# A change to a kernel

A Trainium2 kernel in Tile. Each change is traced through the code before it is run; then its result is given, and at the end why.

## The inputs

From the reference program:

~~~python
D_MODEL = 1024
BATCH = 1
SEQ = 2048
DEPTH = 1
CHUNK = 64
D_S5 = D_MODEL // 2
D_RWKV = D_MODEL - D_S5
S5_GROUP = 16
S5_GROUPS = D_S5 // S5_GROUP
S5_STATE = 64
RWKV_HEAD = 64
RWKV_HEADS = D_RWKV // RWKV_HEAD
W_RANK = 64
A_RANK = 64
G_RANK = 128
N_RW_COLS = 3 * D_RWKV + W_RANK + A_RANK + G_RANK
N_PROJ = D_S5 + N_RW_COLS
D_FF = 4 * D_MODEL
RMS_EPS = 1e-6
GN_EPS = 64e-5
DT_MIN = 1e-3
DT_MAX = 1e-1
kernel_name = "hymba_s5_rwkv7_sandwich_block"
_first_inputs = setup_inputs
_narrow_inputs = setup_inputs
~~~

The reference program's inputs, by name, type and shape:

~~~text
x: float32 [1, 2048, 1024]
g_pre_mix: float32 [1, 1024]
w_in: float32 [1, 1024, 2304]
s5_lam_re: float32 [1, 32, 64]
s5_lam_im: float32 [1, 32, 64]
s5_log_dt: float32 [1, 32]
s5_b_re: float32 [1, 32, 64, 16]
s5_b_im: float32 [1, 32, 64, 16]
s5_c_re: float32 [1, 32, 16, 64]
s5_c_im: float32 [1, 32, 16, 64]
s5_d: float32 [1, 512]
s5_w_glu: float32 [1, 512, 512]
s5_b_glu: float32 [1, 512]
rw_mu: float32 [1, 1792]
rw_w0: float32 [1, 512]
rw_w_up: float32 [1, 64, 512]
rw_a0: float32 [1, 512]
rw_a_up: float32 [1, 64, 512]
rw_g_up: float32 [1, 128, 512]
rw_k_k: float32 [1, 512]
rw_k_a: float32 [1, 512]
rw_r_k: float32 [1, 8, 64]
rw_gn_w: float32 [1, 512]
rw_gn_b: float32 [1, 512]
w_out: float32 [1, 1024, 1024]
g_post_mix: float32 [1, 1024]
g_pre_mlp: float32 [1, 1024]
w_ff_up: float32 [1, 1024, 4096]
w_ff_down: float32 [1, 4096, 1024]
g_post_mlp: float32 [1, 1024]
~~~

## The kernel

This version passes the check below. Parts that the changes do not touch are left out, as marked.

~~~python
import collections
import heapq
import math
from contextlib import ExitStack
import numpy as np
import concourse.bass as bass
import concourse.tile as tile
from concourse import mybir
F32 = mybir.dt.float32
F32R = mybir.dt.float32r
I32 = mybir.dt.int32
AF = mybir.ActivationFunctionType
# ... lines 13 to 16 left out
SEQ, DM, DFF = 2048, 1024, 4096
BLK = 512
# ... lines 19 to 30 left out
NPAR = _o
# ... lines 32 to 44 left out
def constants():
    c = np.zeros((128, NCON), np.float32)
    p = np.arange(128)
    def put(n, v):
        o, w = CO[n]
        c[:, o:o + w] = v
# ... lines 51 to 71 left out
class Engine:
    def __init__(self, chip, name, eng):
        self.chip, self.name, self.eng = chip, name, eng
    def __getattr__(self, op):
        def f(*args, **kw):
# ... lines 77 to 80 left out
            for k, v in kw.items():
                if isinstance(v, bass.AP):
                    (outs if k in ("out", "accum_out") else ins).append(v)
            if self.chip.peek is not None:
                self.chip.peek.append((self.name, outs, ins))
                return
            getattr(self.eng, op)(*args, **kw)
            self.chip.count(self.name, op, outs, ins, kw)
        return f
class Chip:
    def __init__(self, nc):
        self.nc, self.peek = nc, None
        self.free, self.ready, self.used = collections.defaultdict(float), {}, {}
        for n in ("tensor", "vector", "scalar", "gpsimd", "sync"):
# ... lines 95 to 100 stand in the diff
        if e == "tensor":
# ... lines 102 to 108 stand in the diff
            two = psum or op not in ("tensor_scalar", "tensor_copy", "memset")
            return 66 + (1.04 if two else 0.53) * n
        if e == "scalar":
            return (50 if psum else 93) + 0.835 * n + 90 * isinstance(kw.get("bias", kw.get("scale")), bass.AP)
        if e == "gpsimd":
            return 150.0 * n if kw.get("op") == ALU.pow else 70 + 2.26 * n
        return 470
    TICK, WARM = 10240 / 3, 3060
    def warm(self, t):
        return self.cols[int(t / self.TICK) - 1] >= self.WARM
    def needy(self, margin):
        t = self.free["tensor"]
        k = int(t / self.TICK)
        need = (self.WARM - self.cols[k]) * (0.42 if self.cols[k - 1] >= self.WARM else 0.84)
# ... lines 123 to 142 left out
    def count(self, e, op, outs, ins, kw):
# ... lines 144 to 156 left out
        end = self.pe(t, d, op, outs, ins, kw) if e == "tensor" else t + d
        self.free[e] = end
        if e == "sync":
            n = outs[0].nbytes
            self.dma = max(self.dma, t + 1150) + (n() if callable(n) else n) / 357
            end = self.dma + 780
# ... lines 163 to 167 left out
        if e != "sync":
            self.last = max(self.last, end)
# ... lines 170 to 174 left out
OFFSETS = {'s5_tables': -42, 's5_params': -636, 'norms': 352, 'inputs': -39, 'finals': 189, 'rwouts': -897, 'substitutes': -68, 'dense': -786, 'posts': -468, 'hns': 688, 's5_lane': 899, 'chains': -22, 'zfirst': 166, 'inverses': 214, 's5_setup': 208, 'toks': 77, 'gramss': -173}
class K:
    def __init__(self, tc, a, out):
        self.tc, self.nc, self.a, self.out = tc, Chip(tc.nc), a, out
        self.ctx = ExitStack()
        self.eq, self.done, self.closed, self.slots = [], {}, set(), {}
        self.kept = [[self.w_loads(), 0.0, 5.3, None], [self.w_splits(), 0.0, 5.6, None]]
# ... lines 182 to 188 stand in the diff
            for e in self.eq:
                busy |= e[3] | e[4]
# ... lines 191 to 197 stand in the diff
        self.reuse(x, pool, ring, bufs)
        live.add(x.name)
        n = 1
        for d in shape[1:]:
            n *= d
        x = x[0:shape[0], 0:n]
        if len(shape) == 3:
            x = x.rearrange("p (a b) -> p a b", b=shape[2])
        return x
    def take(self, *shape):
        try:
            next(self.tt(*shape))
# ... lines 210 to 212 left out
    def close(self, *xs):
        for x in xs:
            self.closed.add(x.name)
    def t(self, pool, shape, tag, dt=F32, bufs=None):
        kw = {} if bufs is None else {"bufs": bufs}
        x = pool.tile(list(shape), dt, tag=tag, name=tag, **kw)
        self.reuse(x, pool, tag, bufs or pool.bufs)
        return x
# ... lines 221 to 225 left out
    def setup(self):
        nc, a = self.nc, self.a
        self.cp = self.pool("const")
        self.wp = self.pool("w", 3)
        self.ap = self.pool("act", 8)
        self.dr = self.pool("dram", space=DRAM)
# ... lines 232 to 236 left out
        par = self.t(self.cp, [128, NPAR], "par")
        self.par = lambda n, j=0: par[:, PCOL[n] + j:PCOL[n] + j + 1]
        self.parw = lambda n, w: par[:, PCOL[n]:PCOL[n] + w]
        self.loads = [(con, a["con"]), (par, a["par"])]
        self.rstd2 = self.t(self.cp, [128, 16], "rstd2")
        self.hT = self.t(self.dr, [DM, SEQ], "hT")
        self.yT = self.t(self.dr, [512, SEQ], "yT")
# ... lines 244 to 249 stand in the diff
        self.s5c = self.t(self.dr, [16, 128, 2, 256], "s5c")
        self.s5k = self.t(self.cp, [128, 7, 32], "s5k")
        self.s5d = self.t(self.cp, [16, 32], "s5d")
    def derived(self):
        nc, a = self.nc, self.a
        d = self.t(self.cp, [128, 40], "der")
        self.der = {}
        o, steps = 0, []
        for n, src, w, m, b in (("omu", "mu", 14, -1.0, 1.0), ("w0h", "w0", 4, 0.5, 0.0), ("a0h", "a0", 4, 0.5, 0.0),
                                ("kah", "ka", 4, 0.5, 0.0), ("ka1", "ka", 4, -0.5, 1.0), ("bgh", "bglu", 4, 0.5, 0.0)):
            self.der[n] = d[:, o:o + w]
            steps.append((self.der[n], self.parw(src, w), m, b))
            o += w
        raws = []
        for n in ("wa_up", "g_up"):
            raw = self.t(self.ep, [128, BLK], "xc_", bufs=2).rearrange("p (a b) -> p a b", b=128)
# ... lines 266 to 286 left out
    def later(self, f, flag=None, first=False):
# ... lines 288 to 295 left out
    def need(self, *flags):
        for flag in flags:
            if flag not in self.done or self.done[flag] > self.now:
                yield flag
    def fire(self, *flags):
        for flag in flags:
            self.done[flag] = self.nc.last
    def bank(self, tag, shape=(128, BLK), flag=None):
        ring, pool, n = self.banks[tag]
        while len(ring) == n and not self.done.get(ring[0], 1e12) <= self.now:
            yield ring[0]
        if len(ring) == n:
            ring.popleft()
        ring.append(flag)
        return self.t(pool, shape, tag)
# ... lines 311 to 314 left out
        for i, (f, flag, e, ins, outs, own, soon) in enumerate(self.eq):
# ... lines 316 to 330 left out
    def merge(self, streams):
# ... lines 332 to 334 left out
        while any(x not in self.kept for x in h) or self.eq:
# ... lines 336 to 340 left out
            if e and (x is None or e[0] <= x[1]):
                f, flag = self.eq[e[1]][:2]
# ... lines 343 to 380 left out
    def split(self, hi, lo, src, scale=None, eng=None):
        nc = self.nc
        if scale is None:
            nc.scalar.activation(out=hi, in_=src, func=AF.Copy)
            (eng or nc.vector).tensor_tensor(out=lo, in0=src, in1=hi.bitcast(F32), op=ALU.subtract)
        else:
            nc.scalar.activation(out=hi, in_=src, func=AF.Copy, scale=scale)
            nc.vector.scalar_tensor_tensor(out=lo, in0=src, scalar=scale, in1=hi.bitcast(F32),
                                           op0=ALU.mult, op1=ALU.subtract)
    def w_loads(self):
        for i, src in enumerate(self.wl):
            if i >= 3:
                yield from self.need(("ws", i - 3))
            raw = self.t(self.wp, [128, 4, 128], "raw")
# ... lines 395 to 398 left out
    def w_splits(self):
        for i in range(len(self.wl)):
# ... lines 401 to 403 left out
            raw = self.wraw.pop(i)
# ... lines 405 to 412 left out
    def product(self, ps, act, nw, flag=None, first=None):
        nc = self.nc
        for i in range(nw):
            yield from self.need(("ws", self.wi))
            whi, wlo = self.whl.pop(self.wi)
            for k in range(4):
# ... lines 419 to 424 left out
                nc.tensor.matmul(ps, lhsT=whi[:, k], rhs=x[1], start=False, stop=False)
                yield
                nc.tensor.matmul(ps, lhsT=wlo[:, k], rhs=x[0], start=False, stop=l)
                if flag:
                    self.fire(flag + (4 * i + k,))
                if k == 3:
                    self.fire(("wu", self.wi))
                    self.wi += 1
                yield
    def rstd(self, ss, out, n=DM, eps=RMS_EPS):
        nc = self.nc
        w = ss.shape[1]
# ... lines 437 to 443 stand in the diff
            dg = self.t(self.sm, [128, 128], "diag", bufs=2 if self.dyn else 1)
            nc.vector.tensor_scalar(out=dg, in0=self.ident, scalar1=r4[:, tt:tt + 1], scalar2=None, op0=ALU.mult)
# ... lines 446 to 452 stand in the diff
    def phase1(self, blocks=NB):
        nc, a = self.nc, self.a
        cx = ExitStack()
        with cx:
            self.sm = self.pool("small", 1, ctx=cx)
            self.ep = self.pool("elem", 1, ctx=cx)
            self.rings = {"t": (self.pool("tmp", TR, ctx=cx), TR, 520, set()), "s": (self.pool("s5", SR, ctx=cx), SR, 264, set())}
            self.up = self.pool("unit", 2, ctx=cx)
            self.pmm = self.pool("pmm", 2, PSUM, cx)
            self.pgr = self.pool("pgr", GR, PSUM, cx)
            self.ppo = self.pool("ppo", 1, PSUM, cx)
            self.pcu = self.pool("pcu", 2, PSUM, cx)
            p1 = self.p1 = self.pool("p1c", 1, ctx=cx)
# ... lines 466 to 479 left out
            order = []
# ... lines 481 to 486 left out
            self.xs = [self.take(128, BLK) for _ in range(8)]
            for k, x in enumerate(self.xs):
                nc.sync.dma_start(out=x, in_=a["xT"][k * 128:(k + 1) * 128, 0:BLK])
            for x, src in self.loads:
                nc.sync.dma_start(out=x, in_=src)
            for x in self.half + [self.g16, self.yc] + self.st:
                nc.gpsimd.memset(x, 0.0)
            two = lambda w, ms: [w[m][:, 4 * i:4 * i + 4] for m in ms for i in range(2)]
            self.wl = two(a["w_in"], order)
            glu = [a["w_glu"][m] for m in range(4)]
            out = two(a["w_out"], range(8))
            self.wl += out[1::2] * (NB - 1)
# ... lines 499 to 511 stand in the diff
            self.merge([self.derived(), self.chains(), self.norms(), self.inverses(), self.substitutes(), self.toks(), self.inputs(), self.gramss(), self.preps(), self.s5_params(), self.s5_setup(),
                        self.s5_tables(), self.s5_lane(0), self.s5_lane(1), self.s5_lane(2), self.s5_lane(3), self.rwouts(), self.zfirst()])
    def chains(self):
        for u in self.units:
            yield from self.chain(u)
# ... lines 517 to 531 left out
    def first(self):
        nc, a = self.nc, self.a
        xs = self.xs
        ss = yield from self.tt(128, BLK)
# ... lines 536 to 544 left out
        ps = yield from self.bank("gr", (128, 4, 2), ("x0", 0))
# ... lines 546 to 548 left out
        r4 = self.t(self.sm, [128, 4], "rstdx")
# ... lines 550 to 555 left out
        self.rb[0] = yield from self.bcast(r4, ("bc", 0))
# ... lines 557 to 577 left out
    def norm(self, b):
        nc, a = self.nc, self.a
        t0 = b * BLK
        ss = self.t(self.sm, [128, 8], "ssx")
        xs = {}
        def load(q):
            xs[q] = self.t(self.ep, [128, BLK], "xc_", bufs=2)
            r0 = t0 + (q // 2) * 128
            nc.sync.dma_start(out=xs[q], in_=a["x"][r0:r0 + 128, (q % 2) * 512:(q % 2) * 512 + 512])
# ... lines 587 to 594 left out
        r4 = self.t(self.sm, [128, 4], "rstdx")
# ... lines 596 to 599 left out
        self.rb[b] = yield from self.bcast(r4, ("bc", b))
    def act_split(self, b):
# ... lines 602 to 604 left out
        xs = {}
        def load(k):
            xs[k] = self.t(self.ep, [128, BLK], "xc_", bufs=2)
            nc.sync.dma_start(out=xs[k], in_=a["xT"][k * 128:(k + 1) * 128, t0:t0 + BLK])
# ... lines 609 to 624 left out
    def proj(self, flag, last=None, first=None):
        ps = yield from self.bank("mm", flag=flag)
        yield from self.product(ps, self.act, 2, last, first)
        return ps
    def shifted(self, ps, m, flag=None):
# ... lines 630 to 632 left out
        t1 = yield from self.tt(128, BLK)
# ... lines 634 to 647 left out
        mm, (whi, wlo) = self.nc.tensor.matmul, self.lora[n]
# ... lines 649 to 655 left out
        nc, L = self.nc, self.later
        yield from self.need(("in", self.ub, 0))
        self.act = self.nact
        ps = yield from self.proj(("xwa", self.ub), first=("in", self.ub))
# ... lines 660 to 668 left out
        ps = yield from self.proj(("xg0", self.ub))
# ... lines 670 to 690 left out
    def prep(self, u):
        nc, L = self.nc, self.later
        ep, up = self.ep, self.up
# ... lines 694 to 696 left out
        fl = lambda x: x.rearrange("p c t -> p (c t)")
# ... lines 698 to 756 left out
        def in_k():
# ... lines 758 to 760 left out
            sq = yield from self.tt(128, BLK)
# ... lines 762 to 772 left out
        def in_r():
            kr, be, kkr, sq, kn = out["k"]
# ... lines 775 to 779 left out
            rb = yield from self.tt(128, 8, 64)
# ... lines 781 to 801 left out
        def in_n():
            kr, be, kkr, sq, kn = out["k"]
            rk, rb = out["r"]
# ... lines 805 to 823 left out
    def grams(self, u):
        nc, L, up = self.nc, self.later, self.up
# ... lines 826 to 833 left out
        wr, lb, at = u["wr"], u["lb"], u["at"] = [], [], []
# ... lines 835 to 878 left out
        ps = yield from self.bank("gr", (128, 4, 2, 64), ("sv", s))
# ... lines 880 to 894 left out
        for bk in range(4):
# ... lines 896 to 913 left out
    def inverse(self, u):
        nc, ep, s = self.nc, self.ep, u["s"]
        yield from self.need(("yd", s))
        at, yd, yc, g16, half = u["at"], u["yd"], self.yc, self.g16, self.half[u["j"] % 2]
# ... lines 918 to 921 left out
        for bk in range(4):
# ... lines 923 to 928 left out
        def transpose(n):
            xc = self.t(ep, [128, 16, 32], "xc")
            nc.vector.transpose(out=xc[64:n].rearrange("p c t -> p (c t)"), in_=yc[64:n].rearrange("p c t -> p (c t)"))
            return xc
# ... lines 933 to 947 left out
        for bk in range(2):
# ... lines 949 to 968 left out
        for bk in range(2):
# ... lines 970 to 981 left out
    def chain(self, u):
# ... lines 983 to 991 left out
        for c in range(8):
# ... lines 993 to 996 left out
            ss = cu[0:64, 256:384].rearrange("p (h v) -> p h v", h=2)
            for h in range(2):
                nc.tensor.matmul(uo[:, h, :], lhsT=wr[q][:, h, i, :], rhs=sv[q][:, h, i, :], start=h == 0, stop=False,
                                 skip_group_check=True)
# ... lines 1001 to 1010 left out
            for h in range(2):
                nc.tensor.matmul(us[:, h, :], lhsT=yb[:, 8 * h + c, :], rhs=rs[:, h, :], start=False, stop=True,
                                 skip_group_check=True)
# ... lines 1014 to 1019 left out
            for h in range(2):
                nc.tensor.matmul(ss[:, h, :], lhsT=bet[q][:, i, 64 * h:64 * h + 64], rhs=sv[q][:, h, i, :], start=False, stop=True,
                                 skip_group_check=True)
# ... lines 1023 to 1057 left out
        ps = yield from self.bank("gr", flag=("gn", s))
# ... lines 1059 to 1072 left out
    def s5_params(self):
        nc, a, up = self.nc, self.a, self.up
# ... lines 1075 to 1079 left out
        R = [m.rearrange("p a b -> p (a b)")[:, 512 * i:512 * i + 512] for m, _ in self.lanes for i in range(2)]
# ... lines 1081 to 1090 left out
        def par(*gs):
            gs = list(gs)
            while gs:
                for g in list(gs):
                    try:
                        next(g)
                    except StopIteration:
                        gs.remove(g)
                yield
        def ts(out, x, s1, s2=None, op0=MUL, op1=ADD):
            v.tensor_scalar(out=out, in0=x, scalar1=s1, scalar2=s2, op0=op0, **({} if s2 is None else {"op1": op1}))
        def tt(out, x, y, op):
            v.tensor_tensor(out=out, in0=x, in1=y, op=op)
# ... lines 1104 to 1183 left out
        h2, ps, pc = W[2][:, 0:288], W[2][:, 288:576], W[2][:, 576:864]
# ... lines 1185 to 1213 left out
        put = lambda e, t: nc.sync.dma_start(out=pd[:, e], in_=t)
        def cmul(T, o, n, xr, xi, m):
            A, B = ([y[:, 0:32 * n].rearrange("p (g c) -> p g c", c=n) for y in m])
# ... lines 1217 to 1224 left out
        def factors():
# ... lines 1226 to 1249 left out
            x1, x2, t1, t2 = R[4:8]
# ... lines 1251 to 1458 left out
        ps = yield from self.bank("gr", (128, 2, 128), ("sv_", hf, p))
# ... lines 1460 to 1484 left out
        ps = yield from self.bank("gr", (128, 2, 128), ("sy", hf, p))
# ... lines 1486 to 1502 left out
    def rwouts(self):
        nc = self.nc
        yield from self.need(*(("act", self.blocks - 1, k) for k in range(8)))
        A = [(self.t(self.ap, [128, BLK], "ahi", F32R), self.t(self.ap, [128, BLK], "alo", F32R)) for _ in range(4)]
        L = self.later
        for b in range(NB - 1):
            yield from self.need(*(("yT", 4 * b + j) for j in range(4)))
            for k in range(4):
# ... lines 1511 to 1514 left out
                L(lambda y=y, hi=hi, lo=lo: nc.vector.tensor_tensor(out=lo, in0=y, in1=hi.bitcast(F32), op=ALU.subtract),
                  ("rwi", b, k))
                self.close(y)
            for m in range(8):
                ps = yield from self.bank("mm", flag=("rwo", b, m))
                yield from self.product(ps, A, 1, first=("rwi", b))
                o = yield from self.tt(128, BLK)
                L(lambda o=o, ps=ps: nc.scalar.copy(o, ps), ("rwo", b, m))
                L(lambda o=o, m=m, b=b: nc.sync.dma_start(out=self.mixT[b][128 * m:128 * m + 128], in_=o))
                self.close(o)
    def phase2(self):
        nc = self.nc
        cx = ExitStack()
# ... lines 1528 to 1545 stand in the diff
        return x, y
    def zfirst(self):
        self.zact, self.z2 = ([[] for _ in range(NB)] for _ in range(2))
        yield from self.need(*(("act", self.blocks - 1, k) for k in range(8)))
        yield from self.need(*(("s5h", i) for i in range(NL)))
        for k in range(4):
            hi, lo = (self.t(self.ap, [128, BLK], n, F32R) for n in ("ahi", "alo"))
            yield from self.zin(0, k, hi, lo)
    def s5in(self):
        for b in range(1, NB):
            if b >= 2:
                yield from self.need(("go", b - 2))
            for k in range(4):
                hi, lo = yield from self.hl()
                yield from self.zin(b, k, hi.bitcast(F32R), lo.bitcast(F32R))
    def zin(self, b, k, hi, lo):
        nc, L = self.nc, self.later
# ... lines 1563 to 1580 left out
    def rwin(self):
        nc, L = self.nc, self.later
        for b in (NB - 1,):
            yield from self.need(("oo", b - 2))
            for k in range(4):
                y = yield from self.tt(128, BLK)
                nc.sync.dma_start(out=y, in_=self.yT[128 * k:128 * k + 128, BLK * b:BLK * b + BLK])
                hi, lo = yield from self.hl()
                L(lambda y=y, hi=hi: nc.scalar.activation(out=hi.bitcast(F32R), in_=y, func=AF.Copy))
                L(lambda y=y, hi=hi, lo=lo: nc.gpsimd.tensor_tensor(out=lo.bitcast(F32R), in0=y, in1=hi, op=ALU.subtract),
                  ("rw", b, k))
                self.close(y)
                self.yact[b].append((hi, lo))
                yield
    def dense(self):
        yield from self.glu(0)
        for b in range(NB):
# ... lines 1598 to 1609 stand in the diff
        nc, L = self.nc, self.later
        yield from self.need(("z", b, 0))
        z2 = self.z2[b]
        if b == 0:
            for hi, lo in self.zact[0]:
                z = yield from self.tt(128, BLK)
                L(lambda z=z, hi=hi, lo=lo: nc.gpsimd.tensor_tensor(out=z, in0=hi.bitcast(F32), in1=lo.bitcast(F32), op=ALU.add))
                z2.append(z)
        f = 1.0 if b else 2.0
        out = []
        for m in range(4):
            ps = yield from self.bank("mm", flag=("glu", b, m))
            yield from self.product(ps, self.zact[b], 1, first=("z", b) if m == 0 else None)
# ... lines 1623 to 1641 left out
    def wout(self, b):
        nc, L = self.nc, self.later
        sq = yield from self.tt(128, BLK)
        ss = yield from self.tt(128, BLK)
# ... lines 1646 to 1671 left out
        ps = yield from self.bank("gr", (128, 4, 2), flag)
# ... lines 1673 to 1680 left out
    def posts(self):
        nc, L = self.nc, self.later
        for b in range(NB):
            cols = slice(BLK * b, BLK * b + BLK)
            yield from self.need(("mix", b, 7))
            xs = []
            for m in range(8):
                x = yield from self.tt(128, BLK)
                nc.sync.dma_start(out=x, in_=self.a["xT"][128 * m:128 * m + 128, cols])
                xs.append(x)
            ss = self.mixs[b]
            yield 600.0
            r4 = self.t(self.sm, [128, 4], "r4")
            yield from self.tsum(ss, ("ms", b), r4)
            rb = yield from self.bcast(r4, ("mb", b))
            sq = yield from self.hl()
            for m in range(8):
                x, h, q = xs[m], self.mix[b][m], ss if m == 0 else sq[m % 2]
                L(lambda h=h, m=m, rb=rb: nc.vector.scalar_tensor_tensor(out=h, in0=h, scalar=self.par("gpost", m), in1=rb,
                                                                  op0=ALU.mult, op1=ALU.mult))
                L(lambda h=h, x=x: nc.vector.tensor_tensor(out=h, in0=h, in1=x, op=ALU.add))
                L(lambda h=h, m=m, cols=cols: nc.sync.dma_start(out=self.hT[128 * m:128 * m + 128, cols], in_=h),
                  ("hw", b, m))
                L(lambda h=h, q=q: nc.scalar.activation(out=q, in_=h, func=AF.Square))
                self.close(x, h)
                if m:
                    L(lambda q=q, ss=ss: nc.vector.tensor_tensor(out=ss, in0=ss, in1=q, op=ALU.add),
                      ("hsum", b) if m == 7 else None)
            yield from self.need(("hsum", b))
            yield 600.0
# ... lines 1711 to 1856 stand in the diff
        k.setup()
        with tc.manual_schedule():
            k.phase1()
            k.phase2()
def host_inputs(I):
    I = {k: np.asarray(v) for k, v in I.items()}
    o = {}
    c = np.ascontiguousarray
    x = I["x"][0]
    o["x"] = c(x)
    o["xT"] = c(x.T)
    def tiles(w, nk):
        n = w.shape[1] // 128
        return c(w.reshape(nk, 128, n, 128).transpose(2, 1, 0, 3))
    o["w_in"] = tiles(I["w_in"][0], 8)
# ... lines 1872 to 1879 stand in the diff
    names = {"gpm": "g_pre_mix", "mu": "rw_mu", "w0": "rw_w0", "a0": "rw_a0", "kk": "rw_k_k", "ka": "rw_k_a",
             "rk": "rw_r_k", "gnw": "rw_gn_w", "gnb": "rw_gn_b", "bglu": "s5_b_glu", "gpost": "g_post_mix",
             "gpmlp": "g_pre_mlp", "gpostm": "g_post_mlp"}
    o["par"] = c(np.concatenate([cols(I[names[n]][0].reshape(-1)) for n in PCOL], 1))
    two = lambda x, y: np.concatenate([x, y], 0)
    lam = [I["s5_lam_re"][0].T, I["s5_lam_im"][0].T, np.broadcast_to(I["s5_log_dt"][0], (64, 32))]
    lam = np.stack(lam, 1)
    o["s5p"] = c(two(lam, lam))
    br, bi = (I["s5_b_" + n][0].transpose(1, 0, 2).reshape(64, 512) for n in ("re", "im"))
    cr, ci = (I["s5_c_" + n][0].transpose(2, 0, 1).reshape(64, 512) for n in ("re", "im"))
    o["s5b1"], o["s5b2"], o["s5c1"], o["s5c2"] = c(two(br, bi)), c(two(bi, br)), c(two(cr, ci)), c(two(ci, cr))
    o["s5d"] = c(I["s5_d"][0].reshape(32, 16).T)
# ... lines 1892 to 1908 left out
~~~

## The check

Each version is built for the chip and then run in the instruction-level simulator with its race detector on. The run must end, and the outputs must be finite and agree with the reference within bounds. A version can fail by a data race, a semaphore race, a deadlock, NaN or inf, wrong values, a read of memory that it has not written, or a refusal by the build. The simulator fills memory that was never written with NaN and refuses most reads of bytes that still belong to an earlier tile. Tile gives a tile its slot at its first write; tiles of one tag take their slots in the order in which the code first writes them, while other ready work may be reordered; a deadlock over slots is found when the kernel is built.

## Change 1, to the kernel above

~~~diff
--- before.py
+++ after.py
@@ -95,6 +95,7 @@
             setattr(self, n, Engine(self, n, getattr(nc, n)))
         self.old, self.dma = {}, 0.0
         self.last, self.cols = 0.0, collections.defaultdict(float)
+        self.pass_ = 0.42
     def price(self, e, op, outs, ins, kw):
         n = max(x.free_size() for x in outs[:1] + ins)
         psum = any(x.space == PSUM for x in ins)
@@ -102,7 +103,7 @@
             if op == "transpose":
                 return 0.84 * outs[0].free_size()
             n = kw["rhs"].free_size()
-            return 0.42 * n if kw["rhs"].dtype == F32R else 1.68 * max(n, kw["lhsT"].free_size())
+            return self.pass_ * n if kw["rhs"].dtype == F32R else 1.68 * max(n, kw["lhsT"].free_size())
         if e == "vector":
             if op == "reciprocal":
                 return 70 + 6.25 * n
@@ -182,7 +183,7 @@
     def pool(self, name, bufs=1, space=None, ctx=None):
         kw = {} if space is None else {"space": space}
         return (ctx or self.ctx).enter_context(self.tc.tile_pool(name=name, bufs=bufs, **kw))
-    def tt(self, *shape, ring="t"):
+    def tt(self, *shape, ring="t", spare=0):
         pool, bufs, width, live = self.rings[ring]
         while True:
             busy = set()
@@ -191,7 +192,7 @@
             for n in list(live):
                 if n in self.closed and n not in busy:
                     live.discard(n)
-            if len(live) < bufs:
+            if len(live) < bufs - spare:
                 break
             yield "poll"
         x = pool.tile([128, width], F32, tag=ring, name=ring)
@@ -244,6 +245,8 @@
         self.uT = self.t(self.dr, [512, 8, SEQ // 8], "uT")
         self.sT = self.t(self.dr, [512, 8, SEQ // 8], "sT")
         self.mixT = [self.t(self.dr, [DM, BLK], f"mixT{b}") for b in range(NB - 1)]
+        self.xT = [self.t(self.dr, [7, 4, 128, BLK], f"xT{i}") for i in range(2)]
+        self.fT = [self.t(self.dr, [16, 7, 128, BLK], f"fT{i}") for i in range(2)]
         self.pd = self.t(self.dr, [128, 9, 512], "pd")
         self.tz = [self.t(self.dr, [2, 128, 128], f"tz{i}") for i in range(4)]
         self.s5m = self.t(self.dr, [16, 128, 4, 256], "s5m")
@@ -437,7 +440,7 @@
         v = self.t(self.sm, [128, w], "rstd_v")
         nc.gpsimd.tensor_scalar(out=v, in0=ss, scalar1=1.0 / n, scalar2=eps, op0=ALU.mult, op1=ALU.add)
         nc.gpsimd.tensor_tensor(out=out, in0=v, in1=self.mhalf[:, 0:w], op=ALU.pow)
-    def bcast(self, r4, flag):
+    def bcast(self, r4, flag, o=None):
         nc = self.nc
         ps = yield from self.bank("gr", flag=flag)
         for tt in range(4):
@@ -446,7 +449,8 @@
             yield
             nc.tensor.matmul(ps[:, tt * 128:(tt + 1) * 128], lhsT=self.con("ones"), rhs=dg, start=True, stop=True)
         yield
-        o = self.t(self.sm, [128, 512], "rbc")
+        if o is None:
+            o = self.t(self.sm, [128, 512], "rbc")
         nc.scalar.copy(o, ps)
         self.fire(flag)
         return o
@@ -499,13 +503,9 @@
             self.wl += glu
             for b in range(NB):
                 self.wl += (glu + out[0::2] if b + 1 < NB else out)
-            for _ in range(2):
-                for fg in range(16):
-                    self.wl += two(a["w_up"], (2 * fg, 2 * fg + 1))
-                    if fg:
-                        self.wl += [a["w_down"][fg - 1, i] for i in range(4)]
-                self.wl += [a["w_down"][15, i] for i in range(4)]
-            self.wl += [a["w_down"][15, i] for i in range(4)]
+            up = [[w for m in (2 * fg, 2 * fg + 1) for w in two(a["w_up"], (m,))] for fg in range(16)]
+            down = [[a["w_down"][g, q, i] for i in range(4)] for g in range(8) for q in range(2)]
+            self.sets = up + up + down + down
             self.wi, self.wraw, self.whl = 0, {}, {}
             self.units = [dict(b=b, j=j, s=4 * b + j) for b in range(blocks) for j in range(4)]
             self.blocks = blocks
@@ -1528,18 +1528,20 @@
         with cx:
             self.sm = self.pool("small2", 2, ctx=cx)
             self.look, self.dyn = 40, True
-            self.rings = {"t": (self.pool("tmp2", 66, ctx=cx), 66, 512, set())}
+            self.rings = {"t": (self.pool("tmp2", 73, ctx=cx), 73, 512, set())}
             pmm = self.pool("pmm2", 6, PSUM, cx)
             pgr = self.pool("pgr2", 2, PSUM, cx)
             self.banks = {"mm": (collections.deque(), pmm, 6), "gr": (collections.deque(), pgr, 2)}
             self.mhalf = self.t(self.sm, [128, 8], "mhalf", bufs=1)
             nc.vector.memset(self.mhalf, -0.5)
+            nc.pass_ = 0.455
             self.yact, self.mix, self.mixs = ([[] for _ in range(NB)] for _ in range(3))
             self.hs = [None] * NB
-            self.hact = [{}, {}]
-            self.acc = [{}, {}]
-            self.fs = {}
-            self.merge([self.dense(), self.posts(), self.hns(), self.finals(), self.rwin(), self.s5in()])
+            self.acc, self.fs, self.ys = [{}, {}], {}, [{}, {}]
+            self.fraw, self.fop = {}, {}
+            self.plan()
+            self.merge([self.dense(), self.posts(), self.hns(), self.finals(), self.rwin(), self.s5in(),
+                        self.f_loads(), self.f_combine(), self.x_loads(), self.x_splits()])
     def hl(self):
         x = yield from self.tt(128, BLK)
         y = yield from self.tt(128, BLK)
@@ -1598,12 +1600,14 @@
             if b + 1 < NB:
                 yield from self.glu(b + 1)
             yield from self.wout(b)
+        self.wn = 0
         for hf in range(2):
             for fg in range(16):
                 yield from self.ffup(hf, fg)
-                if fg:
-                    yield from self.ffdown(hf, fg - 1)
-            yield from self.ffdown(hf, 15, ((0, 1),) if hf == 0 else ((0,), (1,)))
+        for hf in range(2):
+            for g in range(8):
+                for q in range(2):
+                    yield from self.ffdown(hf, g, q)
     def r(self, act):
         return [(x.bitcast(F32R), y.bitcast(F32R)) for x, y in act]
     def glu(self, b):
@@ -1711,146 +1715,326 @@
             yield from self.tsum(ss, ("hs", b), self.rstd2[:, 4 * b:4 * b + 4])
             self.close(ss, *sq)
             self.fire(("h", b))
+    SEQ = (("A11", "B11", "a"), ("S2", "T2", "b"), ("S3", "T3", "c"), ("S1", "T1", "d"),
+           ("A12", "B21", "a"), ("A22", "T4", "c"), ("S4", "B22", "d"))
+    NOPS, NFEED = 8, 21
     def hns(self):
         nc, L = self.nc, self.later
+        at = {b: i for i, (_, b, _) in enumerate(self.SEQ)}
         for hf in range(2):
+            rb = []
             for tb in range(2):
                 b = 2 * hf + tb
                 yield from self.need(("h", b))
+                o = yield from self.tt(128, BLK)
+                rb.append((yield from self.bcast(self.rstd2[:, 4 * b:4 * b + 4], ("hb", b), o)))
+            for k in range(4):
                 if hf:
-                    yield from self.need(("up", 0, 15))
-                rb = yield from self.bcast(self.rstd2[:, 4 * b:4 * b + 4], ("hb", b))
-                for k in range(8):
-                    yield from self.need(("hw", b, k))
-                    x = yield from self.tt(128, BLK)
-                    nc.sync.dma_start(out=x, in_=self.hT[128 * k:128 * k + 128, BLK * b:BLK * b + BLK])
-                    if tb:
-                        hi, lo = (y.bitcast(F32R) for y in (yield from self.hl()))
-                    else:
-                        hi, lo = (self.t(self.ap, [128, BLK], n, F32R) for n in ("ahi", "alo"))
-                    L(lambda x=x, k=k, rb=rb: nc.vector.scalar_tensor_tensor(out=x, in0=x, scalar=self.par("gpmlp", k),
-                                                                             in1=rb, op0=ALU.mult, op1=ALU.mult))
-                    L(lambda x=x, hi=hi: nc.scalar.activation(out=hi, in_=x, func=AF.Copy))
-                    L(lambda x=x, hi=hi, lo=lo: nc.vector.tensor_tensor(out=lo, in0=x, in1=hi.bitcast(F32), op=ALU.subtract),
-                      ("hn", hf, tb, k))
-                    self.close(x)
-                    self.hact[hf][tb, k] = (hi, lo)
+                    yield from self.need(("up", 0, 3 * k + 2))
+                x = []
+                for kk in (k, 4 + k):
+                    for tb in range(2):
+                        b = 2 * hf + tb
+                        yield from self.need(("hw", b, kk))
+                        y = yield from self.tt(128, BLK)
+                        nc.sync.dma_start(out=y, in_=self.hT[128 * kk:128 * kk + 128, BLK * b:BLK * b + BLK])
+                        L(lambda y=y, kk=kk, r=rb[tb]: nc.vector.scalar_tensor_tensor(
+                            out=y, in0=y, scalar=self.par("gpmlp", kk), in1=r, op0=ALU.mult, op1=ALU.mult))
+                        x.append(y)
+                yield from self.sums(x, lambda n: self.xT[hf][at[n], k], lambda n: ("xt", hf, at[n], k))
+                yield
+            self.close(*rb)
+    def sums(self, x, to, flag):
+        nc, L = self.nc, self.later
+        b11, b12, b21, b22 = x
+        def put(n, y):
+            d = to(n)
+            L(lambda: nc.sync.dma_start(out=d, in_=y), flag(n))
+        sub = lambda o, y, z: L(lambda: nc.vector.tensor_tensor(out=o, in0=y, in1=z, op=ALU.subtract))
+        put("B11", b11)
+        t1 = yield from self.tt(128, BLK)
+        sub(t1, b12, b11)
+        self.close(b11)
+        t2 = yield from self.tt(128, BLK)
+        sub(t2, b22, t1)
+        put("T2", t2)
+        sub(b12, b22, b12)
+        put("T3", b12)
+        self.close(b12)
+        put("T1", t1)
+        self.close(t1)
+        put("B21", b21)
+        t4 = yield from self.tt(128, BLK)
+        sub(t4, b21, t2)
+        self.close(b21, t2)
+        put("T4", t4)
+        self.close(t4)
+        put("B22", b22)
+        self.close(b22)
+    def plan(self):
+        f = self.feed = []
+        for hf in range(2):
+            for j in range(7):
+                for k in range(4):
+                    f.append((("xt", hf, j, k), self.xT[hf][j, k], ("xu", 0, j) if hf else None, ("x", hf, j, k), 4 * j + k < 8))
+        n = 0
+        for hf in range(2):
+            for g in range(8):
+                for j in range(7):
+                    for i in range(2):
+                        room = ("fu", n - self.NFEED) if n >= self.NFEED else ("xu", 1, min(6, n // 3))
+                        f.append((("ft", hf, 2 * g + i, j), self.fT[hf][2 * g + i, j], room, ("f", n), n % self.NFEED < 8))
+                        n += 1
+    def x_loads(self):
+        nc = self.nc
+        for i, (src, at, room, name, fixed) in enumerate(self.feed):
+            yield from self.need(src)
+            if room:
+                yield from self.need(room)
+            if i >= 6:
+                yield from self.need(("xs", i - 6))
+            if fixed:
+                hi, lo = (self.t(self.ap, [128, BLK], n, F32R) for n in ("ahi", "alo"))
+            else:
+                hi, lo = (y.bitcast(F32R) for y in (yield from self.hl()))
+            nc.sync.dma_start(out=lo.bitcast(F32), in_=at)
+            self.fraw[i] = (hi, lo)
+            self.fire(("xl", i))
+            yield
+    def x_splits(self):
+        nc = self.nc
+        for i, (_, _, _, name, _) in enumerate(self.feed):
+            yield from self.need(("xl", i))
+            hi, lo = self.fraw.pop(i)
+            yield lo
+            self.split(hi, lo, lo.bitcast(F32), eng=self.either())
+            self.fop[name] = (hi, lo)
+            self.fire(("xs", i), name)
+            yield
+    def either(self):
+        nc = self.nc
+        return nc.vector if nc.free["vector"] < nc.free["gpsimd"] + 300 else nc.gpsimd
+    def f_loads(self):
+        nc = self.nc
+        for i, s in enumerate(self.sets):
+            if i:
+                yield from self.need(("fc", i - 1))
+            x = {}
+            for n in ("A21", "A22", "A11", "A12"):
+                if n in ("A21", "A11"):
+                    if i == 0:
+                        yield from self.need(("ws", len(self.wl) - 1))
+                    x[n] = self.t(self.wp, [128, 4, 128], "raw")
+                else:
+                    x[n] = yield from self.tt(128, 4, 128)
+                nc.sync.dma_start(out=x[n], in_=s[("A11", "A12", "A21", "A22").index(n)])
+                self.fraw["w", i, n] = x[n]
+                self.fire(("fl", i, n))
+                yield
+    def f_combine(self):
+        nc = self.nc
+        yield from self.need(("wu", len(self.wl) - 1))
+        n = 0
+        for i in range(len(self.sets)):
+            x = {}
+            for b in ("A21", "A22", "A11", "A12"):
+                yield from self.need(("fl", i, b))
+                x[b] = self.fraw.pop(("w", i, b))
+                if b == "A22":
+                    x["S1"] = yield from self.tt(128, 4, 128)
+                    yield x["A21"]
+                    yield x["A22"]
+                    nc.vector.tensor_tensor(out=x["S1"], in0=x["A21"], in1=x["A22"], op=ALU.add)
                     yield
+                if b == "A11":
+                    break
+            for name, _, _ in self.SEQ:
+                if n >= self.NOPS:
+                    yield from self.need(("fwu", n - self.NOPS))
+                if n % self.NOPS < 3:
+                    hi, lo = (self.t(self.wp, [128, 4, 128], t, F32R) for t in ("whi", "wlo"))
+                else:
+                    hi = (yield from self.tt(128, 4, 128)).bitcast(F32R)
+                    lo = (yield from self.tt(128, 4, 128)).bitcast(F32R)
+                if name == "S2":
+                    x["S2"] = yield from self.tt(128, 4, 128)
+                    nc.vector.tensor_tensor(out=x["S2"], in0=x["S1"], in1=x["A11"], op=ALU.subtract)
+                    yield
+                elif name == "S3":
+                    x["S3"] = x["A21"]
+                    nc.vector.tensor_tensor(out=x["S3"], in0=x["A11"], in1=x["A21"], op=ALU.subtract)
+                    self.fire(("fc", i))
+                    yield
+                elif name == "A12":
+                    yield from self.need(("fl", i, "A12"))
+                    x["A12"] = self.fraw.pop(("w", i, "A12"))
+                elif name == "S4":
+                    x["S4"] = x["S2"]
+                    nc.vector.tensor_tensor(out=x["S4"], in0=x["A12"], in1=x["S2"], op=ALU.subtract)
+                    self.close(x["A12"])
+                    yield
+                src = x[name]
+                yield src
+                self.split(hi, lo, src, eng=self.either())
+                if name in ("S1", "A22", "S4"):
+                    self.close(src)
+                self.fop["w", n] = (hi, lo)
+                self.fire(("fw", n))
+                n += 1
+                yield
     def mms(self, ps, w, x, first, last):
         nc = self.nc
-        nc.tensor.matmul(ps, lhsT=w[0], rhs=x[0], start=first, stop=False)
-        yield
-        nc.tensor.matmul(ps, lhsT=w[0], rhs=x[1], start=False, stop=False)
-        yield
-        nc.tensor.matmul(ps, lhsT=w[1], rhs=x[0], start=False, stop=last)
-        yield
-    def weights(self):
-        yield from self.need(("ws", self.wi))
-        return self.whl.pop(self.wi)
-    def wdone(self):
-        self.fire(("wu", self.wi))
-        self.wi += 1
+        nc.tensor.matmul(ps, lhsT=w[0], rhs=x[0], start=first, stop=False, skip_group_check=True)
+        yield
+        nc.tensor.matmul(ps, lhsT=w[0], rhs=x[1], start=False, stop=False, skip_group_check=True)
+        yield
+        nc.tensor.matmul(ps, lhsT=w[1], rhs=x[0], start=False, stop=last, skip_group_check=True)
+        yield
+    def wpair(self, n):
+        yield from self.need(("fw", n))
+        return self.fop["w", n]
+    def wdone(self, n):
+        for x in self.fop.pop(("w", n)):
+            self.close(x)
+        self.fire(("fwu", n))
     def ffup(self, hf, fg):
         nc, L = self.nc, self.later
-        A = self.fa = getattr(self, "fa", {})
-        for m in range(2):
-            ps = []
-            for tb in range(2):
-                x = yield from self.bank("mm", flag=("up", hf, fg, m, tb))
-                ps.append(x)
-            for i in range(2):
-                w = yield from self.weights()
-                for tb in range(2):
-                    for k in range(4):
-                        kk = 4 * i + k
-                        if fg == 0 and m == 0:
-                            yield from self.need(("hn", hf, tb, kk))
-                        yield from self.mms(ps[tb], (w[0][:, k], w[1][:, k]), self.hact[hf][tb, kk], kk == 0, kk == 7)
-                self.wdone()
-            for tb in range(2):
+        s = 16 * hf + fg
+        bank, t = {}, {}
+        add = lambda o, y, p: nc.vector.tensor_tensor(out=o, in0=y, in1=p, op=ALU.add)
+        for j, (_, _, bn) in enumerate(self.SEQ):
+            if j < 4:
+                bank[bn] = yield from self.bank("mm", flag=("bk", s, bn))
+            else:
+                yield from self.need(("mid", s, bn))
+            ps = bank[bn]
+            w = yield from self.wpair(self.wn)
+            for k in range(4):
+                yield from self.need(("x", hf, j, k))
+                yield from self.mms(ps, (w[0][:, k], w[1][:, k]), self.fop["x", hf, j, k], j < 4 and k == 0, k == 3)
+            self.wdone(self.wn)
+            self.wn += 1
+            if fg == 15:
+                for k in range(4):
+                    x = self.fop.pop(("x", hf, j, k))
+                    if 4 * j + k >= 8:
+                        self.close(*x)
+                self.fire(("xu", hf, j))
+            if j == 0:
+                m = t["m"] = yield from self.tt(128, BLK)
+                L(lambda m=m, p=ps: nc.scalar.copy(m, p), ("mid", s, "a"))
+            elif j == 1:
+                L(lambda m=m, p=ps: add(m, m, p), ("bk", s, "b"))
+            elif j == 2:
+                u = t["u"] = yield from self.tt(128, BLK)
+                L(lambda u=u, m=m, p=ps: add(u, m, p), ("mid", s, "c"))
+            elif j == 3:
+                L(lambda u=u, p=ps: add(u, u, p), ("mid", s, "d"))
+                L(lambda u=u: nc.scalar.activation(out=u, in_=u, func=AF.Relu))
+                L(lambda u=u: nc.scalar.activation(out=u, in_=u, func=AF.Square))
+            else:
                 r = yield from self.tt(128, BLK)
-                s = yield from self.tt(128, BLK)
-                hi, lo = yield from self.hl()
-                L(lambda r=r, p=ps[tb]: nc.scalar.activation(out=r, in_=p, func=AF.Relu), ("up", hf, fg, m, tb))
-                L(lambda r=r, s=s: nc.gpsimd.tensor_tensor(out=s, in0=r, in1=r, op=ALU.mult))
-                L(lambda r=r, hi=hi: nc.scalar.activation(out=hi.bitcast(F32R), in_=r, func=AF.Square))
-                L(lambda s=s, hi=hi, lo=lo: nc.vector.tensor_tensor(out=lo.bitcast(F32R), in0=s, in1=hi, op=ALU.subtract),
-                  ("fa", hf, fg, m, tb))
-                self.close(r, s)
-                A[fg % 2, m, tb] = (hi.bitcast(F32R), lo.bitcast(F32R))
-        if fg == 15:
-            for (tb, _), x in self.hact[hf].items():
-                if tb:
-                    self.close(*x)
-            self.fire(("up", hf, 15))
-    def ffdown(self, hf, fg, order=((0, 1),)):
+                t[j] = r
+                if j == 4:
+                    L(lambda r=r, p=ps: nc.scalar.activation(out=r, in_=p, func=AF.Relu), ("bk", s, "a"))
+                else:
+                    L(lambda r=r, m=m, p=ps: add(r, m, p), ("bk", s, bn))
+                    L(lambda r=r: nc.scalar.activation(out=r, in_=r, func=AF.Relu))
+                L(lambda r=r: nc.scalar.activation(out=r, in_=r, func=AF.Square))
+        self.close(m)
+        self.fire(("up", hf, fg))
+        yield from self.sums((t[4], t[6], t[5], u), lambda n: self.fT[hf][fg, [y for _, y, _ in self.SEQ].index(n)],
+                             lambda n: ("ft", hf, fg, [y for _, y, _ in self.SEQ].index(n)))
+    def ffdown(self, hf, g, q):
         nc, L = self.nc, self.later
+        f0 = 14 * (8 * hf + g)
         acc = self.acc[hf]
-        for tbs in order:
-            for mp in range(4):
-                w = yield from self.weights()
-                for m in (2 * mp, 2 * mp + 1):
-                    for tb in tbs:
-                        yield from self.ffdown1(hf, fg, m, tb, [(w[0][:, i], w[1][:, i]) for i in (2 * (m % 2), 2 * (m % 2) + 1)])
-                self.wdone()
-        for m in range(2):
-            for tb in range(2):
-                self.close(*self.fa[fg % 2, m, tb])
-    def ffdown1(self, hf, fg, m, tb, w):
+        first, last = g == 0, g == 7
+        into = {0: "16", 1: "16", 2: "75", 3: "75", 4: "11", 5: "74", 6: "53"}
+        for e in range(2):
+            mp = 2 * q + e
+            s = (hf, g, mp)
+            bank = {}
+            for j, (_, _, bn) in enumerate(self.SEQ):
+                if j < 4:
+                    bank[bn] = yield from self.bank("mm", flag=("bk", s, bn))
+                else:
+                    yield from self.need(("mid", s, bn))
+                ps = bank[bn]
+                w = yield from self.wpair(self.wn + j)
+                for i in range(2):
+                    yield from self.need(("f", f0 + 2 * j + i))
+                    yield from self.mms(ps, (w[0][:, 2 * e + i], w[1][:, 2 * e + i]), self.fop["f", f0 + 2 * j + i],
+                                        j < 4 and i == 0, i == 1)
+                if mp == 3:
+                    for i in range(2):
+                        n = f0 + 2 * j + i
+                        x = self.fop.pop(("f", n))
+                        if n % self.NFEED >= 8:
+                            self.close(*x)
+                        self.fire(("fu", n))
+                if e:
+                    self.wdone(self.wn + j)
+                flag = ("mid" if j in (0, 2, 3) else "bk", s, bn)
+                if first and j not in (1, 3):
+                    a = acc[mp, into[j]] = yield from self.tt(128, BLK)
+                    L(lambda a=a, p=ps: nc.scalar.copy(a, p), flag)
+                else:
+                    a = acc[mp, into[j]]
+                    L(lambda a=a, p=ps: nc.vector.tensor_tensor(out=a, in0=a, in1=p, op=ALU.add), flag)
+                if last and j >= 3:
+                    if j != 4:
+                        b = acc[mp, "16"]
+                        L(lambda a=a, b=b: nc.vector.tensor_tensor(out=a, in0=a, in1=b, op=ALU.add))
+                    m, tb = {3: (1, 1), 4: (0, 0), 5: (1, 0), 6: (0, 1)}[j]
+                    yield from self.fsum(hf, 2 * mp + m, tb, a, mp == 3)
+            if last:
+                self.close(acc[mp, "16"])
+        self.wn += 7
+    def fsum(self, hf, m, tb, y, end):
         nc, L = self.nc, self.later
-        acc = self.acc[hf]
-        flag = ("dn", hf, fg, m, tb)
-        ps = yield from self.bank("mm", flag=flag)
-        for k in range(2):
-            if m == 0:
-                yield from self.need(("fa", hf, fg, k, tb))
-            yield from self.mms(ps, w[k], self.fa[fg % 2, k, tb], k == 0, k == 1)
-        if fg == 0:
-            a = acc[m, tb] = yield from self.tt(128, BLK)
-            L(lambda: nc.scalar.copy(a, ps), flag)
+        self.ys[hf][m, tb] = y
+        ss = self.fs.get((hf, tb))
+        sq = yield from self.tt(128, BLK)
+        L(lambda: nc.scalar.activation(out=sq, in_=y, func=AF.Square))
+        if ss is None:
+            self.fs[hf, tb] = sq
         else:
-            a = acc[m, tb]
-            L(lambda: nc.vector.tensor_tensor(out=a, in0=a, in1=ps, op=ALU.add), flag)
-        if fg == 15:
-            if m == 0:
-                self.fs[hf, tb] = yield from self.tt(128, BLK)
-            ss = self.fs[hf, tb]
-            sq = ss
-            if m:
-                sq = yield from self.tt(128, BLK)
-            L(lambda: nc.scalar.activation(out=sq, in_=a, func=AF.Square))
-            if m:
-                L(lambda: nc.vector.tensor_tensor(out=ss, in0=ss, in1=sq, op=ALU.add), ("fs", hf, tb) if m == 7 else None, True)
-                self.close(sq)
+            end = end and m == 7 - tb
+            L(lambda: nc.vector.tensor_tensor(out=ss, in0=ss, in1=sq, op=ALU.add), ("fs", hf, tb) if end else None, True)
+            self.close(sq)
     def finals(self):
         nc, L = self.nc, self.later
         for hf in range(2):
             for tb in range(2):
                 b = 2 * hf + tb
                 cols = slice(BLK * b, BLK * b + BLK)
-                yield from self.need(("up", hf, 15))
-                xs = []
-                for m in range(8):
-                    x = yield from self.tt(128, BLK)
-                    nc.sync.dma_start(out=x, in_=self.hT[128 * m:128 * m + 128, cols])
-                    xs.append(x)
+                xs = {}
+                def load(m):
+                    xs[m] = yield from self.tt(128, BLK)
+                    nc.sync.dma_start(out=xs[m], in_=self.hT[128 * m:128 * m + 128, cols])
+                yield from self.need(("f", 14 * (8 * hf + 8) - 1))
+                ahead = 8 if hf else 3
+                for m in range(ahead):
+                    yield from load(m)
                 yield from self.need(("fs", hf, tb))
                 ss = self.fs[hf, tb]
-                last = hf and tb
-                if not last:
+                if not hf:
                     yield 600.0
                 r4 = self.t(self.sm, [128, 4], "r4")
                 yield from self.tsum(ss, ("fm", b), r4)
                 self.close(ss)
                 rb = yield from self.bcast(r4, ("fb", b))
                 for m in range(8):
-                    x, y = xs[m], self.acc[hf][m, tb]
+                    x, y = xs[m], self.ys[hf][m, tb]
                     L(lambda y=y, m=m, rb=rb: nc.vector.scalar_tensor_tensor(out=y, in0=y, scalar=self.par("gpostm", m), in1=rb,
                                                                              op0=ALU.mult, op1=ALU.mult))
                     e = nc.gpsimd if m % 2 else nc.vector
                     L(lambda y=y, x=x, e=e: e.tensor_tensor(out=y, in0=y, in1=x, op=ALU.add))
                     L(lambda y=y, m=m, cols=cols: nc.sync.dma_start(out=self.out[128 * m:128 * m + 128, cols], in_=y))
                     self.close(x, y)
+                    if m + ahead < 8:
+                        yield from load(m + ahead)
 def layer(tc, args, out):
     k = K(tc, args, out)
     with k.ctx:
@@ -1872,8 +2056,8 @@
     o["w_glu"] = tiles(I["s5_w_glu"][0], 4)
     o["w_out"] = tiles(I["w_out"][0], 8)
     o["w_up"] = tiles(I["w_ff_up"][0], 8)
-    w = I["w_ff_down"][0].reshape(16, 2, 128, 4, 2, 128)
-    o["w_down"] = c(w.transpose(0, 3, 2, 4, 1, 5)).reshape(16, 4, 128, 4, 128)
+    w = I["w_ff_down"][0].reshape(8, 2, 2, 128, 2, 2, 2, 128)
+    o["w_down"] = c(w.transpose(0, 4, 6, 2, 3, 5, 1, 7)).reshape(8, 2, 4, 128, 4, 128)
     o["wa_up"] = c(np.concatenate([I["rw_w_up"][0], I["rw_a_up"][0]], 0))
     o["g_up"] = c(I["rw_g_up"][0])
     cols = lambda v: v.reshape(-1, 128).T
~~~

### Trace

1. The diff, hunk by hunk.
- `Chip.pass_` sets the modelled matmul price (0.42, later 0.455).
- `tt` gains `spare=0`; `bcast` gains `o`.
- `setup` adds DRAM tiles `xT` [7,4,128,512] and `fT` [16,7,128,512], two each.
- `self.wl` loses the feed-forward weights; `self.sets` holds 16+16+16+16 sets of four quadrants.
- Ring "t" in phase 2 goes from 66 to 73 slots, and four streams join `merge`.
- `dense` runs all `ffup`, then all `ffdown`.
- `hns`, `sums`, `plan`, `x_loads`, `x_splits`, `f_loads` and `f_combine` are new or rewritten, as are `ffup`, `ffdown`, `fsum` and `finals`.
- The host reorders `w_down` to [8,2,4,128,4,128].

2. Does the seven-product algebra hold? With P1=A11·B11, P6=S2·T2, P7=S3·T3 and P5=S1·T1, `sums` gives T1=b12-b11, T2=b22-T1, T3=b22-b12 and T4=b21-T2. `f_combine` gives S1=A21+A22, S2=S1-A11, S3=A11-A21 and S4=A12-S2. T4 has the sign opposite to the usual one, so its product must be added.
In `ffup`, m=P1, then m=P1+P6. u=m+P7, then u+P5, is C22. Bank a holds P1+P2, which is C11. `add(r, m, p)` with bank c gives m+P7+P4, which is C21, and with bank d gives m+P5+P3, which is C12. All four are right.

3. Quadrants of the up weights. `two(a["w_up"], (m,))` gives K halves 0 and 1 of row block m, so a set reads A11, A12, A21, A22. `s[(...).index(n)]` uses that order. `x` in `hns` is (k,tb0), (k,tb1), (4+k,tb0), (4+k,tb1), which is b11, b12, b21, b22. The relu and square come only after each quadrant is complete, and m is never squared.

4. Down weights. Rows split as g,i,khalf,p and columns as q,e,mhalf,c. The transpose (0,4,6,2,3,5,1,7) gives g,q,mhalf,khalf,p,e,i,c. Slot `2 * e + i` selects rows of fg=2g+i, and the feature block is 4g+2i+khalf. `fT[hf][2 * g + i, j]` holds B made from (t4,t6,t5,u), whose K halves are blocks 2fg and 2fg+1. They match. The output block is 2mp+mhalf, as `fsum` receives it.

5. The accumulators of `ffdown`. "16" gets P1 and P6; "75" gets P7 and P5; "11" gets P1+P2; "74" gets P7+P4; "53" gets P5+P3. At g=7, j=3 adds "16" to "75" for (1,1), j=4 takes "11" for (0,0), and j=5 and j=6 add "16". By j=3 "16" has had its j=1 addition. The end flag at mp=3 arrives in the order (7,1), (6,0), (7,0), (6,1); `m == 7 - tb` picks (7,0) and (6,1), each the last of its tb.

6. PSUM. Bank a is written by j=0 with start, read by the copy, then extended by j=4 with start=False after `need(("mid", s, bn))`. The Trainium skill's PSUM page says that a synchronised read in the middle of a group is allowed and that the bits stay set until a `first_mm` in that bank. Banks b, c and d are separate tiles. Six slots: the next unit's a and b take the last two, and its c waits on ("bk",s,"a"), fired at j=4. At j=5 and j=6 the old c and d are still needed and still held by their flags. No later matmul is needed to free an earlier bank.

7. Operand counters. `f_combine` raises n seven times per set, and `wn` rises seven per `ffup` and per (g,q). n=0,1,2 take the three whi/wlo slots. n=8 waits for fwu 0, so the fourth request finds a used slot. Feed items 0 to 7 use the eight ahi/alo slots, and item 28 waits on ("xu",0,0). f items 0,1,2 wait xu(1,0) and 3 to 5 wait xu(1,1), so item 3 is merely late. n=21 waits fu 0 and lands again in a fixed slot. The last n=223 has 223%21=13, a ring pair.

8. The raw slots. In order they are A21_0, A11_0, A21_1, A11_1, and the fourth reuses the slot of A11_0 or of A21_0, whichever is released first; A21_0 now holds S3_0. `self.fire(("fc", i))` comes before the split that reads S3. Can the load overtake it? After "fc", `f_loads` emits A21_1 (free slot), A22_1 (ring), and only then A11_1, with a yield after each. `f_combine` already owns hi and lo and has only `yield src` before the split. If the order did flip, the release would still wait for that split. Tile orders the bytes; no race follows.

9. In-place and dtype. `self.split(hi, lo, lo.bitcast(F32), ...)` reads src for hi and subtracts with out over in0, element on element. GpSimd operands are all SBUF, and PSUM is read only by scalar and vector, with one PSUM input each. The DMA writes lo as F32 and the last writer before the matmul writes F32R. The Trainium skill does not say more on this.

10. Names. The class attribute `SEQ` is used as `self.SEQ`; methods that use bare `SEQ` still reach the global 2048. `put` binds d and y per call. `fsum` closes over its own arguments. Streams outside `OFFSETS`, such as `rwin`, already ran.

11. Space. Seven more slots of 2048 bytes add 14 KiB. Printed: 73·2 = 146 KiB, ap 32 KiB, wp 18 KiB, together 196 KiB, plus rbc 4 KiB and diag 1 KiB in small2. The constants' widths are left out, so the total cannot be formed. Against about 208 KiB roughly 7 KiB remain for con, par and the rest.

12. Ring deadlock. Can the 73 slots lock up? The x feed holds 20 pairs, 40 slots, until fg=15, and `rb` holds two until the sums finish. Weights take five pairs plus up to six raw or sum tiles, 16. `ffup` needs about eight. That is about 66. At the start `posts(3)` also holds mix 8, ss 1 and xs 8, so the sum can pass 73, and progress depends on who polls first. `posts` takes its xs in one run when mix is ready, just as `f_combine` starts, and then needs only two more before it frees 16. `merge` is left out, so this is the open risk.

13. Later in the ring: feed 26, weights 16, accs 20, two sums and three residuals come to 67. For hf=1 first trips, 16 old `ys` stay while `finals` drains; eleven or so slots cover two mp, about 18 µs of matmuls, and `finals` frees faster. At the end the feed shrinks to 12, which leaves room for `ahead = 8`.

14. Weighing. Algebra, layouts, flags and PSUM groups all close. The riskiest new access is the reload of a raw slot over S3, closed by the slot's release. What remains is the ring contention of step 12 and the space of step 11; neither is shown to fail. The forecast is a pass, with deadlock the likeliest alternative.

Verdict before the run: it passes the check (chance of passing: 68 in 100).

### Result

The version passed the check. It also gave the right result on a Trainium2 chip.

## Why change 1 passed

A near version produced NaN or inf:

~~~text
NonfiniteError: xT0_76 has 65536 nan elements, 100%
~~~

From that version to this one:

~~~diff
--- before.py
+++ after.py
@@ -1748,5 +1748,7 @@
         nc, L = self.nc, self.later
         b11, b12, b21, b22 = x
-        put = lambda n, y: L(lambda: nc.sync.dma_start(out=to(n), in_=y), flag(n))
+        def put(n, y):
+            d = to(n)
+            L(lambda: nc.sync.dma_start(out=d, in_=y), flag(n))
         sub = lambda o, y, z: L(lambda: nc.vector.tensor_tensor(out=o, in0=y, in1=z, op=ALU.subtract))
         put("B11", b11)
~~~

The easiest place to break is the destination of the spill DMAs in `sums`. `hns` passes `lambda n: self.xT[hf][at[n], k]`, which reads `hf` and `k` of the running generator. `put` hands its DMA to `L`, and `merge` issues it from `self.eq` afterwards, by which time `hns` may have moved to the next `k`. In this version `d = to(n)` fixes the address at the call, while `k` is still the right one.

The near version wrote `out=to(n)` inside the deferred lambda, but evaluated `flag(n)` at once. The flag therefore announced block (j, k) while the DMA could write a later `k`. `x_loads` waited on that flag and read a block of `xT0` still unwritten. The message fits: 65536 elements are 128 × 512, one whole block of `xT0_76`, all NaN. Which j and k it was, the message does not say. That the queue lagged past a step of `k` follows from the two runs, since the moment at which `to(n)` is evaluated is all that differs; by how much it lagged is not printed.

The call in `ffup` closes over its own arguments `hf` and `fg`, which never change, so `fT` would have been safe either way. The deciding rule is Python's late binding of closures, visible in the code; the NaN comes from the simulator's fill.

The trace in hindsight. Step 10 decided it with "`put` binds d and y per call", but never said that `to` reads the changing `k` of `hns`; step 14 named the raw slot reload as the riskiest access instead.

Step 8 is false in "has only `yield src` before the split": after `self.fire(("fc", i))` there stands a bare `yield`, then `yield src`. Its "Tile orders the bytes; no race follows" for a flipped order rests on the slot's release, which waits for that split.

Steps 12 and 13 rest on the left-out `merge` for who polls first, and step 11 on unprinted constant widths. The pass settles that the build fits in SBUF and that the 73 slots do not lock up in this schedule. The recounted sums of 66, 67 and 223%21=13 hold.

To carry over. When a change queues closures to run later from inside a generator loop, check for each name whether it is evaluated at the call or at the run, and whether the address and its ready flag are fixed at the same moment.
